# Softmax normalisation, head-output evacuation and engine balance in the attention section of the mixer schedule

A Trainium2 kernel in Tile, reviewed for correctness before it was run.

## The reference

~~~python
import math
import jax, jax.numpy as jnp
from jax import lax
import numpy as np
D_MODEL = 1024
BATCH = 1
SEQ = 256
DEPTH = 2
HEAD_DIM = 64
A_HEADS = 4
IDX_HEADS = 8
IDX_DIM = 64
DSA_TOPK_MAX = 256
DSA_IDX_SCALE = (IDX_HEADS ** -0.5) * (IDX_DIM ** -0.5)
B_HEADS = 4
MOBA_BLOCK = 256
MOBA_TOPK = 3
MOBA_Q_CHUNK = 64
C_HEADS = 8
Q_BLOCK = 128
D_FF = 2816
ROPE_THETA = 10000.0
RMS_EPS = 1e-6
A_WIDTH = A_HEADS * HEAD_DIM
B_WIDTH = B_HEADS * HEAD_DIM
C_WIDTH = C_HEADS * HEAD_DIM
MIX_WIDTH = A_WIDTH + B_WIDTH + C_WIDTH
IN_SIZES = (A_WIDTH, HEAD_DIM, HEAD_DIM, IDX_HEADS * IDX_DIM, IDX_DIM, IDX_HEADS,
            B_WIDTH, B_WIDTH, B_WIDTH,
            C_WIDTH, C_WIDTH, C_WIDTH, C_HEADS, C_WIDTH)
IN_WIDTH = sum(IN_SIZES)
kernel_name = "hybrid_dsa_moba_fox_macaron"
def rms_norm(x, g):
    xf = x.astype(jnp.float32)
    y = xf * lax.rsqrt(jnp.mean(xf * xf, axis=-1, keepdims=True) + RMS_EPS)
    return (y * g.astype(jnp.float32)).astype(x.dtype)
def rope_tables(seq, dim):
    inv = 1.0 / (ROPE_THETA ** (jnp.arange(0, dim, 2, dtype=jnp.float32) / dim))
    ang = jnp.arange(seq, dtype=jnp.float32)[:, None] * inv[None, :]
    return jnp.cos(ang), jnp.sin(ang)
def apply_rope(x, cos, sin):
    x1, x2 = jnp.split(x.astype(jnp.float32), 2, axis=-1)
    c = cos[None, :, None, :]
    s = sin[None, :, None, :]
    return jnp.concatenate([x1 * c - x2 * s, x2 * c + x1 * s], axis=-1).astype(x.dtype)
def swiglu(x, w_gate, w_up, w_down):
    return (jax.nn.silu(x @ w_gate) * (x @ w_up)) @ w_down
def dsa_attention(q, k, v, qi, ki, wi):
    B, S, H, D = q.shape
    topk = min(DSA_TOPK_MAX, S // 4)
    scale = D ** -0.5
    key_pos = jnp.arange(S)
    ki_f = ki.astype(jnp.float32)
    def block(i):
        q0 = i * Q_BLOCK
        qb = lax.dynamic_slice_in_dim(q, q0, Q_BLOCK, 1)
        qib = lax.dynamic_slice_in_dim(qi, q0, Q_BLOCK, 1).astype(jnp.float32)
        wib = lax.dynamic_slice_in_dim(wi, q0, Q_BLOCK, 1).astype(jnp.float32)
        qpos = q0 + jnp.arange(Q_BLOCK)
        causal = key_pos[None, :] <= qpos[:, None]
        idx_logits = jnp.einsum('bqhe,bse->bqhs', qib, ki_f)
        score = jnp.einsum('bqh,bqhs->bqs', wib * DSA_IDX_SCALE, jax.nn.relu(idx_logits))
        score = jnp.where(causal[None], score, -jnp.inf)
        _, sel = lax.top_k(score, topk)
        valid = sel <= qpos[None, :, None]
        kg = jax.vmap(lambda kk, ii: kk[ii])(k, sel)
        vg = jax.vmap(lambda vv, ii: vv[ii])(v, sel)
        s = jnp.einsum('bqhd,bqkd->bhqk', qb, kg).astype(jnp.float32) * scale
        s = jnp.where(valid[:, None], s, -jnp.inf)
        p = jax.nn.softmax(s, axis=-1).astype(v.dtype)
        return jnp.einsum('bhqk,bqkd->bqhd', p, vg)
    out = lax.map(block, jnp.arange(S // Q_BLOCK))
    return out.transpose(1, 0, 2, 3, 4).reshape(B, S, H * D)
def moba_attention(q, k, v):
    B, S, H, D = q.shape
    scale = D ** -0.5
    nblk = -(-S // MOBA_BLOCK)
    pad = nblk * MOBA_BLOCK - S
    kp = jnp.pad(k, ((0, 0), (0, pad), (0, 0), (0, 0)))
    vp = jnp.pad(v, ((0, 0), (0, pad), (0, 0), (0, 0)))
    kbh = kp.reshape(B, nblk, MOBA_BLOCK, H, D).transpose(0, 3, 1, 2, 4)
    vbh = vp.reshape(B, nblk, MOBA_BLOCK, H, D).transpose(0, 3, 1, 2, 4)
    kmean = jnp.mean(kbh.astype(jnp.float32), axis=3)
    n_sel = min(MOBA_TOPK, nblk - 1)
    blk_ids = jnp.arange(nblk)
    in_blk = jnp.arange(MOBA_BLOCK)
    def chunk(i):
        q0 = i * MOBA_Q_CHUNK
        own = q0 // MOBA_BLOCK
        qb = lax.dynamic_slice_in_dim(q, q0, MOBA_Q_CHUNK, 1)
        qpos = q0 + jnp.arange(MOBA_Q_CHUNK)
        k_own = lax.dynamic_index_in_dim(kbh, own, 2, keepdims=False)
        v_own = lax.dynamic_index_in_dim(vbh, own, 2, keepdims=False)
        own_pos = own * MOBA_BLOCK + in_blk
        s_own = jnp.einsum('bqhd,bhkd->bhqk', qb, k_own).astype(jnp.float32) * scale
        s_own = jnp.where((own_pos[None, :] <= qpos[:, None])[None, None], s_own, -jnp.inf)
        if n_sel == 0:
            p = jax.nn.softmax(s_own, axis=-1).astype(v.dtype)
            return jnp.einsum('bhqk,bhkd->bqhd', p, v_own)
        gate = jnp.einsum('bqhd,bhnd->bhqn', qb.astype(jnp.float32), kmean)
        gate = jnp.where((blk_ids < own)[None, None, None], gate, -jnp.inf)
        _, sel = lax.top_k(gate, n_sel)
        valid = sel < own
        gather = jax.vmap(jax.vmap(lambda kk, ii: kk[ii]))
        kg = gather(kbh, sel)
        vg = gather(vbh, sel)
        s_sel = jnp.einsum('bqhd,bhqnkd->bhqnk', qb, kg).astype(jnp.float32) * scale
        s_sel = jnp.where(valid[..., None], s_sel, -jnp.inf)
        s_sel = s_sel.reshape(B, H, MOBA_Q_CHUNK, n_sel * MOBA_BLOCK)
        p = jax.nn.softmax(jnp.concatenate([s_sel, s_own], axis=-1), axis=-1).astype(v.dtype)
        p_sel = p[..., :n_sel * MOBA_BLOCK].reshape(B, H, MOBA_Q_CHUNK, n_sel, MOBA_BLOCK)
        p_own = p[..., n_sel * MOBA_BLOCK:]
        return (jnp.einsum('bhqnk,bhqnkd->bqhd', p_sel, vg)
                + jnp.einsum('bhqk,bhkd->bqhd', p_own, v_own))
    out = lax.map(chunk, jnp.arange(S // MOBA_Q_CHUNK))
    return out.transpose(1, 0, 2, 3, 4).reshape(B, S, H * D)
def forgetting_attention(q, k, v, log_f):
    B, S, H, D = q.shape
    scale = D ** -0.5
    c = jnp.cumsum(log_f, axis=1).transpose(0, 2, 1)
    key_pos = jnp.arange(S)
    def block(i):
        q0 = i * Q_BLOCK
        qb = lax.dynamic_slice_in_dim(q, q0, Q_BLOCK, 1)
        cq = lax.dynamic_slice_in_dim(c, q0, Q_BLOCK, 2)
        qpos = q0 + jnp.arange(Q_BLOCK)
        s = jnp.einsum('bqhd,bkhd->bhqk', qb, k).astype(jnp.float32) * scale
        s = s + cq[..., None] - c[:, :, None, :]
        s = jnp.where((key_pos[None, :] <= qpos[:, None])[None, None], s, -jnp.inf)
        p = jax.nn.softmax(s, axis=-1).astype(v.dtype)
        return jnp.einsum('bhqk,bkhd->bqhd', p, v)
    out = lax.map(block, jnp.arange(S // Q_BLOCK))
    return out.transpose(1, 0, 2, 3, 4).reshape(B, S, H * D)
def hybrid_mixer(u, w_in, forget_bias, a_q_norm, a_k_norm, b_q_norm, b_k_norm,
                 c_q_norm, c_k_norm, w_out, cos, sin):
    B, S, _ = u.shape
    proj = u @ w_in
    splits = np.cumsum(np.array(IN_SIZES))[:-1].tolist()
    (aq, ak, av, iq, ik, iw, bq, bk, bv, cq, ck, cv, cf, cg) = jnp.split(proj, splits, axis=-1)
    aq = apply_rope(rms_norm(aq.reshape(B, S, A_HEADS, HEAD_DIM), a_q_norm), cos, sin)
    ak = apply_rope(rms_norm(ak.reshape(B, S, 1, HEAD_DIM), a_k_norm), cos, sin)[:, :, 0]
    iq = apply_rope(iq.reshape(B, S, IDX_HEADS, IDX_DIM), cos, sin)
    ik = apply_rope(ik.reshape(B, S, 1, IDX_DIM), cos, sin)[:, :, 0]
    o_a = dsa_attention(aq, ak, av, iq, ik, iw)
    bq = apply_rope(rms_norm(bq.reshape(B, S, B_HEADS, HEAD_DIM), b_q_norm), cos, sin)
    bk = apply_rope(rms_norm(bk.reshape(B, S, B_HEADS, HEAD_DIM), b_k_norm), cos, sin)
    o_b = moba_attention(bq, bk, bv.reshape(B, S, B_HEADS, HEAD_DIM))
    cq = rms_norm(cq.reshape(B, S, C_HEADS, HEAD_DIM), c_q_norm)
    ck = rms_norm(ck.reshape(B, S, C_HEADS, HEAD_DIM), c_k_norm)
    log_f = jax.nn.log_sigmoid(cf.astype(jnp.float32) + forget_bias.astype(jnp.float32))
    o_c = forgetting_attention(cq, ck, cv.reshape(B, S, C_HEADS, HEAD_DIM), log_f)
    o_c = o_c * jax.nn.sigmoid(cg)
    return jnp.concatenate([o_a, o_b, o_c], axis=-1) @ w_out
def setup_inputs(seed: int = 0) -> dict:
    key = jax.random.key(seed)
    ks = jax.random.split(key, 24)
    def w(k, shape, fan_in):
        return jax.random.normal(k, shape, jnp.float32) * (fan_in ** -0.5)
    def gain(k, shape):
        return 1.0 + 0.05 * jax.random.normal(k, shape, jnp.float32)
    return {
        "x": jax.random.normal(ks[0], (BATCH, SEQ, D_MODEL), jnp.float32),
        "ffn1_norm": gain(ks[1], (DEPTH, D_MODEL)),
        "ffn1_w_gate": w(ks[2], (DEPTH, D_MODEL, D_FF), D_MODEL),
        "ffn1_w_up": w(ks[3], (DEPTH, D_MODEL, D_FF), D_MODEL),
        "ffn1_w_down": w(ks[4], (DEPTH, D_FF, D_MODEL), D_FF),
        "mix_norm": gain(ks[5], (DEPTH, D_MODEL)),
        "w_in": w(ks[6], (DEPTH, D_MODEL, IN_WIDTH), D_MODEL),
        "forget_bias": jax.random.uniform(ks[7], (DEPTH, C_HEADS), jnp.float32, 1.0, 4.0),
        "a_q_norm": gain(ks[8], (DEPTH, HEAD_DIM)),
        "a_k_norm": gain(ks[9], (DEPTH, HEAD_DIM)),
        "b_q_norm": gain(ks[10], (DEPTH, HEAD_DIM)),
        "b_k_norm": gain(ks[11], (DEPTH, HEAD_DIM)),
        "c_q_norm": gain(ks[12], (DEPTH, HEAD_DIM)),
        "c_k_norm": gain(ks[13], (DEPTH, HEAD_DIM)),
        "w_out": w(ks[14], (DEPTH, MIX_WIDTH, D_MODEL), MIX_WIDTH),
        "ffn2_norm": gain(ks[15], (DEPTH, D_MODEL)),
        "ffn2_w_gate": w(ks[16], (DEPTH, D_MODEL, D_FF), D_MODEL),
        "ffn2_w_up": w(ks[17], (DEPTH, D_MODEL, D_FF), D_MODEL),
        "ffn2_w_down": w(ks[18], (DEPTH, D_FF, D_MODEL), D_FF),
    }
def reference(x, ffn1_norm, ffn1_w_gate, ffn1_w_up, ffn1_w_down, mix_norm, w_in, forget_bias,
              a_q_norm, a_k_norm, b_q_norm, b_k_norm, c_q_norm, c_k_norm, w_out,
              ffn2_norm, ffn2_w_gate, ffn2_w_up, ffn2_w_down):
    S = x.shape[1]
    cos, sin = rope_tables(S, HEAD_DIM)
    h = x
    for l in range(DEPTH):
        h = h + 0.5 * swiglu(rms_norm(h, ffn1_norm[l]), ffn1_w_gate[l], ffn1_w_up[l], ffn1_w_down[l])
        h = h + hybrid_mixer(rms_norm(h, mix_norm[l]), w_in[l], forget_bias[l],
                             a_q_norm[l], a_k_norm[l], b_q_norm[l], b_k_norm[l],
                             c_q_norm[l], c_k_norm[l], w_out[l], cos, sin)
        h = h + 0.5 * swiglu(rms_norm(h, ffn2_norm[l]), ffn2_w_gate[l], ffn2_w_up[l], ffn2_w_down[l])
    return h
_drawn_inputs = setup_inputs
def setup_inputs(seed=0):
    import zlib
    import numpy as np
    out = dict(_drawn_inputs(seed))
    spreads = {}
    factors = {'a_q_norm': 6.051,
     'a_k_norm': 5.381,
     'b_q_norm': 6.539,
     'b_k_norm': 7.018,
     'c_q_norm': 6.051,
     'c_k_norm': 5.632}
    for name, (base, spread) in spreads.items():
        noise = np.random.default_rng([zlib.crc32(name.encode()), seed]).standard_normal(out[name].shape)
        drawn = base * np.exp(spread * noise) if base else spread * noise
        out[name] = __import__('jax').numpy.asarray(drawn.astype(out[name].dtype))
    for name, factor in factors.items():
        out[name] = (out[name] * factor).astype(out[name].dtype)
    return out
~~~

## The kernel before

This version passed the check below.

Parts that the change does not touch are left out, as marked.

~~~python
import itertools
from contextlib import ExitStack
import numpy as np
import concourse.bass as bass
import concourse.tile as tile
from concourse import mybir
from concourse._compat import with_exitstack
F32 = mybir.dt.float32
F32R = mybir.dt.float32r
I32 = mybir.dt.int32
AF = mybir.ActivationFunctionType
ALU = mybir.AluOpType
AX = mybir.AxisListType
PSUM = bass.MemoryType.PSUM
P = 128
S = 256
D = 1024
KT = D // P
DFF = 2816
NF = DFF // P
DEPTH = 2
HD = 64
TOPK = 64
LATE = S - TOPK
EPS = 1e-6
NEG = -1e30
IDX_SCALE = (8 ** -0.5) * (64 ** -0.5)
RSQRT_MAGIC = 1597463007.0 - (1 << 22) - (1 << 30)
RAW_BUFS = 5
SPLIT_BUFS = 8
HID_BUFS = 6
DOWN_LAG = 4
WARM = 6
BRIDGE = 3
P_BUFS = 4
EARLY = "S j a Q q m0 e0 m1 e1 m2 e2 b0 b1 m3 j B0 B1 e3"
AC_ORDER = """
    h0 n0 d0 C n1 d1 d2 d3 T c0 F0 k0 F1 y0 y1 c1 k1 W s2 v0 v1 m4 m5 g o0 L0 o1 L1 e4 e5 s3 s4
    h1 m6 m7 n2 G4 d5 e6 e7 l q q n3 d6 d7 m8 m9 h2 h3
    F2 f3 y2 y3 s5 v2 v3 e8 e9 m10 m11 e10 e11 o2 L2 o3 L3 n4 j
    r0 r1 n5 j F4 F5 y4 y5 h4 j v4 v5 o4 o5 L4 L5 j
    p h5 h6 h7 Z r2 N p r3 p r4 p M x2 p x3 p
"""
B_TURN, A_ROPE, B_STEP, A_ROOT, A_TURN, SUMS_STEP, TOP_STEP, A_STEP = 18, 18, 20, 21.3, 28.5, 21, 15, 30
CHUNKS = [
    ("iq", [(384, 512, 0)]),
    ("ib", [(896, 328, 0), (3272, 8, 328)]),
    ("b", [(1224, 512, 0)]),
    ("a", [(0, 384, 0)]),
    ("ck", [(2248, 512, 0)]),
    ("cq", [(1736, 512, 0)]),
    ("cv", [(2760, 512, 0)]),
    ("cg", [(3280, 512, 0)]),
]
OUT_ORDER = [2, 3, 0, 1, 4, 5, 6, 7]
class Weights:
    def __init__(self, tc, raw_pool, split_pool):
        self.nc = tc.nc
        self.raw_pool, self.split_pool = raw_pool, split_pool
# ... lines 60 to 71 left out
    def issue(self):
        while self.n_dma < len(self.raws) and self.n_dma < self.n_raw_done + RAW_BUFS:
            shape, parts = self.raws[self.n_dma]
            n = shape[0] * shape[1]
            t = self.raw_pool.tile([P, 2048], F32, name="raw", tag="raw")
# ... lines 77 to 81 left out
    def load(self, raw, i):
        at, src = self.raws[raw][1][i]
        self.nc.sync.dma_start(self.raw_tiles[raw][at], src)
    def pump(self, count=1, low=None):
        for _ in range(count):
            if self.n_split - self.n_used >= SPLIT_BUFS - 1:
                return
            if self.n_split < len(self.units):
                self.high()
            if self.n_low < self.n_split - (self.n_split < len(self.units)):
                self.low(low)
    def high_tiles(self):
        raw, view, n, shape = self.units[self.n_split]
        src = view(self.raw_tiles[raw])
        h = self.split_pool.tile([P, 1024], F32R, name="wh", tag="wh")
        l = self.split_pool.tile([P, 1024], F32R, name="wl", tag="wl")
# ... lines 98 to 102 left out
        return src, hv, lv
    def high(self):
        src, hv, _ = self.high_tiles()
        self.nc.scalar.copy(hv, src)
    def low(self, engine=None):
        hv, lv = self.split_tiles[self.n_low]
        (engine or self.nc.vector).tensor_tensor(lv, self.srcs[self.n_low], hv.bitcast(F32), op=ALU.subtract)
        self.low_done()
    def low_done(self):
# ... lines 112 to 121 left out
    def take(self):
        while self.n_low <= self.n_used:
            self.low()
        r = self.split_tiles.pop(self.n_used)
        self.n_used += 1
        return r
@with_exitstack
def kernel_body(ctx: ExitStack, tc: tile.TileContext, x, ffn1_norm, ffn1_w_gate, ffn1_w_up, ffn1_w_down,
# ... lines 130 to 132 left out
    cp = ctx.enter_context(tc.tile_pool(name="cp", bufs=1))
    raw_pool = ctx.enter_context(tc.tile_pool(name="raw", bufs=RAW_BUFS))
    split_pool = ctx.enter_context(tc.tile_pool(name="split", bufs=SPLIT_BUFS))
    xp = ctx.enter_context(tc.tile_pool(name="xp", bufs=1))
    hp = ctx.enter_context(tc.tile_pool(name="hp", bufs=HID_BUFS))
    tp = ctx.enter_context(tc.tile_pool(name="tp", bufs=9))
    sm = ctx.enter_context(tc.tile_pool(name="sm", bufs=4))
    at = ctx.enter_context(tc.tile_pool(name="at", bufs=1))
    pp = ctx.enter_context(tc.tile_pool(name="pp", bufs=4))
    psum = ctx.enter_context(tc.tile_pool(name="psum", bufs=4, space=PSUM))
    dp = ctx.enter_context(tc.tile_pool(name="dp", bufs=1, space=bass.MemoryType.DRAM))
    ctx.enter_context(tc.manual_schedule())
    V, A, G, T = nc.vector, nc.scalar, nc.gpsimd, nc.tensor
    def bank(tag):
        return psum.tile([P, 512], F32, name="ps_" + tag, tag=tag)
    def turn(ps, i, src):
        for e, b in enumerate(ps):
            r = slice(64 * e, 64 * e + 64)
            T.transpose(b[:, 64 * i:64 * i + 64], src[r], ident[r, r])
    def turned(ps, dst, copies):
        for e, copy in enumerate(copies):
            d = dst[..., 64 * e:64 * e + 64]
            n = 64
# ... lines 156 to 160 left out
            else:
                src = src.rearrange("p (a b j) -> p a b j", a=d.shape[1], j=64)
            copy(d, src)
    def by_block(ap):
        return ap.rearrange("p h (t c) -> p (h t) c", c=P)
    def tmp(n):
        return tp.tile([P, 512], F32, name="tmp", tag="tmp")[:, :n]
    trunk = xp.tile([P, 2, D], F32, name="trunk")
    cst = cp.tile([P, 3 * P + 2 * LATE], F32, name="cst")
    ident = cp.tile([P, P], F32, name="ident")
    rows, more_rows = tmp(P)[:16], tmp(P)[:32]
    gT = cp.tile([P, 48], F32, name="gT")
    def load_gains(to, g, eng):
        eng.dma_start(to, g.rearrange("l (k p) -> (l k) p", p=P))
    def turn_gains():
        ps = bank("gu")
        T.transpose(ps[:, :16], rows, ident[:16, :16])
        V.tensor_copy(gT[:, 0:16], ps[:, :16])
    ones = cp.tile([P, P], F32, name="ones")
    G.memset(ones, 1.0)
    minus_half = cp.tile([P, 32], F32, name="minus_half")
# ... lines 182 to 188 left out
    load_gains(rows, ffn1_norm, nc.scalar)
    A.activation(tmp(P), ones, AF.Exp)
    def head_gains(l):
        gb = at.tile([P, 4, HD], F32, name="gb", tag="sg")
        for i, g in enumerate((a_q_norm, a_k_norm, b_q_norm, b_k_norm)):
            nc.sync.dma_start(gb[:, i], bass.AP(tensor=g.tensor, offset=g.offset + l * HD, ap=[[0, P], [1, HD]]))
        return gb
    W = Weights(tc, raw_pool, split_pool)
    def add_ffn(wg, wu, wd, first=False):
        gsrc, usrc, dsrc = (w.rearrange("(k p) c -> p k c", p=P) for w in (wg, wu, wd))
        rid = {}
        def half(kind, i):
            j = i // 2
            if (kind, j) not in rid:
                if kind == "d":
                    rid[kind, j] = W.add_raw((2, D), [(np.s_[:], dsrc[:, 2 * j:2 * j + 2, :])])
# ... lines 205 to 213 left out
            if kind == "d":
                W.add_unit(rid[kind, j], lambda r, o=o: r[:, o:o + 1, :], D, 1)
            elif first and j == 0:
                W.add_unit(rid[kind, j], lambda r, o=o: r[:, 4 * o:4 * o + 4], D, 4)
# ... lines 218 to 266 left out
    fb = cp.tile([P, DEPTH, 8], F32, name="fb")
    gc = cp.tile([P, 2, DEPTH], F32, name="gc")
# ... lines 269 to 278 left out
    causal = cp.tile([P, 3 * P], F32, name="causal")
    cqa = [at.tile([P, 8, HD], F32, name=f"cqa{t}", tag=f"cqa{t}") for t in range(2)]
    cka = [at.tile([P, 8, HD], F32, name=f"cka{t}", tag=f"cka{t}") for t in range(2)]
    va = [at.tile([P, 8, HD], F32, name=f"va{t}", tag=f"va{t}") for t in range(2)]
    lf = at.tile([P, 2, 8], F32, name="lf", tag="lf")
    sums_of = dp.tile([8, S], F32, name="sums_of")
    vA = [at.tile([P, HD], F32, name=f"vA{t}", tag=f"vA{t}") for t in range(2)]
    vB = [at.tile([P, 4, HD], F32, name=f"vB{t}", tag=f"vB{t}") for t in range(2)]
# ... lines 287 to 292 left out
    def rsqrt(dst, src, per, n, tag):
        y = sm.tile([P, 32], F32, name="y_" + tag, tag="y_" + tag, bufs=1)[:, :n]
# ... lines 295 to 297 left out
    class Norm:
        def __init__(self, which, l):
            self.col = 16 * which + 8 * l
            self.x = xp.tile([P, KT, 2, S], F32R, name="xhl", tag="xhl")
            self.h, self.l = self.x[:, :, 0], self.x[:, :, 1]
            self.ss = sm.tile([P, 4], F32, name="ss4", tag="ss4")
        def high(self, m, src):
            A.activation(self.h[:, m], src, AF.Copy, scale=gT[:, self.col + m:self.col + m + 1])
        def low(self, m, src):
            V.scalar_tensor_tensor(self.l[:, m], src, gT[:, self.col + m:self.col + m + 1],
                                   self.h[:, m].bitcast(F32), op0=ALU.mult, op1=ALU.subtract)
        def turn(self, mp, tag="acc"):
            ps = bank(tag).rearrange("p (m s) -> p m s", m=2)
            for t in range(2):
# ... lines 312 to 326 left out
        def sums(self):
            a = sm.tile([P, 2], F32, name="msq", tag="msq")
            V.tensor_tensor(a, self.ss[:, 0:2], self.ss[:, 2:4], op=ALU.add)
            self.r = rsqrt(a, a, 1.0 / D, 2, "n")
        def broadcast(self, more=False):
# ... lines 332 to 336 left out
            self.rb = xp.tile([P, S], F32, name="rb", tag="rb")
# ... lines 338 to 349 left out
    def ffn(norm, nxt, aside=None, first=False):
# ... lines 351 to 370 left out
        class Pair:
            def __init__(self, ws=None):
                self.ws = ws or [[[v[:, k] for k in range(KT)] for v in W.take()] for _ in range(2)]
                self.ps = [bank("gu").rearrange("p (a b) -> p a b", a=2) for _ in range(2)]
            def wide(self, ks):
                for w, ps in zip(self.ws, self.ps):
                    for k in ks:
# ... lines 378 to 382 left out
            def swapped(self, between):
# ... lines 384 to 390 left out
                return self.ps
            def both(self, ks=range(KT)):
                self.wide(ks)
                self.narrow(ks)
                return self.ps
        def summed(ps):
# ... lines 397 to 399 left out
            return o
        def gated(t_):
            V.tensor_tensor(t_, t_, norm.rb, op=ALU.mult)
            th = tmp(S)
            A.activation(th, t_, AF.Tanh, scale=0.5)
            return t_, th
        def hidden(f, t_, th, u, pumps=1):
            late = f >= NF - 2
            V.tensor_tensor(t_, u, t_, op=ALU.mult)
            hh = hp.tile([P, S], F32R, name="hh", tag="hh")
            hl = hp.tile([P, S], F32R, name="hl", tag="hl")
# ... lines 411 to 420 left out
        def opening():
            low = [W.high_tiles() for _ in range(2)]
            p0, p1 = (Pair([[[v[:, k, f * P:(f + 1) * P] for k in range(4)] for v in (h, l)] for _, h, l in low])
                      for f in range(2))
            def split(i, m, high, E):
                src, h, l = low[i]
                ks = slice(2 * m, 2 * m + 2)
                high(h[:, ks], src[:, ks])
                E.tensor_tensor(l[:, ks], src[:, ks], h[:, ks].bitcast(F32), op=ALU.subtract)
            def wide(i, k):
                for p in (p0, p1):
                    mm(p.ps[i], p.ws[i][0][k], norm.x[:, k], k == 0, False)
            def narrow(i, k):
                for p in (p0, p1):
                    mm(p.ps[i][:, 0], p.ws[i][1][k], norm.h[:, k], False, False)
            def turn(mp):
                ps = []
                for m in (2 * mp, 2 * mp + 1):
# ... lines 439 to 567 left out
    tab = at.tile([P, 4, 2, 2, HD], F32, name="tab")
    gq = at.tile([P, HD], F32, name="gq")
# ... lines 570 to 580 left out
    def mixer(l, norm, nxt):
# ... lines 582 to 592 left out
        def rope(x, ta, tb, E=G):
            n = x.shape[1]
            bc = lambda a: a[:, None, :].to_broadcast([P, n, a.shape[1]])
            b = tp.tile([P, S], F32, name="swapped", tag="swapped", bufs=2)
# ... lines 597 to 613 left out
        def minus(rs, n, tag):
            m = sm.tile([P, 32], F32, name="minus_" + tag, tag="minus_" + tag, bufs=1)[:, :n]
            G.tensor_scalar(m, rs, -1.0, None, op0=ALU.mult)
            return m
        def evac(dst, ps, t, scale=None):
            A.activation(dst, ps, AF.Copy, scale=norm.r[:, t:t + 1])
        def products(bs, cols, q, k, start):
            for e, b in enumerate(bs):
                rows_ = slice(HD * e, HD * (e + 1))
                mm(b[:, cols], q[rows_], k[rows_], start, True)
        st = {}
        def index_queries():
            ps = [bank("gu")[:, :2 * LATE].rearrange("p (a s) -> p a s", a=2) for _ in range(4)]
            qs = [hp.tile([P, S], F32, name="iqr", tag="hl")[:, :LATE] for _ in range(4)]
            iqT = st["iqT"] = at.tile([P, 4, S], F32, name="iqT", tag="kT")
# ... lines 629 to 661 left out
        def post_ib(ps):
            ss = sm.tile([P, 2, 4], F32, name="ssbq", tag="ss")
            st["iw"] = at.tile([P, 2, 8], F32, name="iw", tag="iw")
            fg = at.tile([P, 2, 8], F32, name="fg", tag="fg")
            la = at.tile([P, 2, 8], F32, name="la", tag="la")
            small = [at.tile([P, 80], F32, name=f"ix{t}", tag=f"ix{t}") for t in range(2)]
            rot = [hp.tile([P, S], F32, name="bqr", tag="hl") for _ in range(2)]
            ikd = [at.tile([P, 2, HD], F32, name=f"ikd{t}", tag=f"kd{t}") for t in range(2)]
# ... lines 670 to 700 left out
            st["ikT"] = at.tile([P, 1, S], F32, name="ikT", tag="qs")
# ... lines 702 to 706 left out
            at_step(10, turn_ik)
            def index(t, before=None):
                n = P * (t + 1)
                per = 4 // (t + 1)
# ... lines 711 to 714 left out
                for j in range(4):
                    i = j % per
                    products(bs[j // per], slice(i * n, (i + 1) * n), st["iqT"][:, j, t * P:(t + 1) * P],
                             st["ikT"][:, 0, :n], i == 0)
                sc = st["score"][t]
                for g, pair in enumerate(bs):
                    rl = [tmp(512) for _ in pair]
                    if before:
                        before()
# ... lines 724 to 730 left out
            def index_begin():
                st["score"] = [at.tile([P, P * (t + 1)], F32, name=f"score{t}", tag=f"score{t}") for t in range(2)]
                st["cmask"] = [causal[:, 0:P], causal[:, P:]]
            at_step(10, index_begin)
            at_step(11, lambda: index(1))
            st["index"] = index
            def topk(t):
                m8 = sm.tile([P, 8], F32, name="m8", tag="m8")
                V.max(out=m8, in_=st["score"][t])
                V.match_replace(out=st["score"][t], in_to_replace=m8, in_values=st["score"][t], imm_value=-3e38)
            def amask_begin():
                st["amask"] = at.tile([P, 4 * P], F32, name="amask", tag="amask")
# ... lines 743 to 752 left out
            for r in range(TOPK // 8):
                at_step(TOP_STEP + 2 * r, lambda: topk(1))
                at_step(TOP_STEP + 4 + 1.4 * r, lambda: topk(0))
            def cumsum():
                b = bank("acc")[:8, :S]
                for t in range(2):
                    T.transpose(b[:, t * P:(t + 1) * P], lf[:, t], ident)
                st["sums"] = tmp(S)[:8]
                V.tensor_tensor_scan(st["sums"], ones[:8, 0:1].to_broadcast([8, S]), b, 0.0, op0=ALU.mult,
                                     op1=ALU.subtract)
            def sums_out():
                nc.sync.dma_start(sums_of, st["sums"])
            def sums_in():
                low, high = (at.tile([P, 4, 2, P], F32, name="later" + k, tag=k) for k in ("kT", "later"))
                first = tab.rearrange("p a b t d -> p (a b t d)").rearrange("p (h c) -> p h c", c=P)
                st["later"], st["first"] = (low, high), first
                src = sums_of
                for dst, h, n in ((first, 0, P), (low, 0, S), (high, 4, S)):
                    to = dst.rearrange("p h b c -> p h (b c)") if n == S else dst
                    k = to.shape[1]
# ... lines 773 to 777 left out
        def causal_part(i):
            x = st["first"][:, 2 * i:2 * i + 4] if i % 2 == 0 else st["later"][i // 2][:, :, 1]
            mask = st["amask"][:, None, 3 * P:].to_broadcast([P, 4, P])
            G.tensor_tensor(x, x, mask, op=ALU.add)
        def late_causal(_):
            A.copy(st["amask"][:, 3 * P:], causal[:, 0:P])
            for i in range(2, 4):
                causal_part(i)
        def post_a(ps):
            ss = sm.tile([P, 2, 5], F32, name="ssa", tag="ss")
            rot = [hp.tile([P, S], F32, name="aqr", tag="hl") for _ in range(2)]
            ak = [at.tile([P, 1, HD], F32, name=f"ak{t}", tag=f"ak{t}") for t in range(2)]
            akd = [at.tile([P, 2, HD], F32, name=f"akd{t}", tag=f"kd{t}") for t in range(2)]
# ... lines 791 to 799 left out
            for t in range(2):
                at_step(A_ROPE + t, lambda t=t: a_rope(t))
            def a_norm():
                for t in range(2):
# ... lines 804 to 809 left out
            def a_turn():
                st["aT"] = at.tile([P, 3, S], F32, name="aT", tag="qs")
                for dst, xs in ((st["aT"][:, 0:2], [[r[:, P * j:P * (j + 1)] for r in rot] for j in range(2)]),
                                (st["aT"][:, 2:3], [[d.rearrange("p a b -> p (a b)") for d in akd]])):
                    ps = bank("acc")[:, :S * len(xs)]
                    for j, x in enumerate(xs):
                        for t in range(2):
                            T.transpose(ps[:, S * j + P * t:S * j + P * (t + 1)], x[t], ident)
                    A.copy(dst, ps.rearrange("p (j s) -> p j s", s=S))
            at_step(A_TURN, a_turn)
        def post_b(ps):
            ss = sm.tile([P, 2, 4], F32, name="ssbk", tag="ss")
            rot = [hp.tile([P, S], F32, name="bkr", tag="hl") for _ in range(2)]
# ... lines 823 to 835 left out
            def bk_turn():
                bT = st["bT"] = at.tile([P, 4, S], F32, name="bT", tag="later")
                ps = [bank("acc") for _ in range(2)]
                for j in range(2):
                    for i, x in enumerate((st["bq"], rot)):
                        for t in range(2):
                            turn(ps, 4 * j + 2 * i + t, x[t][:, j * P:(j + 1) * P])
                def out():
                    for j in range(2):
                        turned([p[:, S * j:S * (j + 1)] for p in ps], by_block(bT[:, 2 * j:2 * j + 2]), (A.copy,) * 2)
                st["index"](0, out)
            at_step(13, bk_norm)
            at_step(B_TURN - 0.2, bk_turn)
            def qk_b(kind, h):
                return st["bT"][:, h // 2 * 2], st["bT"][:, h // 2 * 2 + 1]
            st["B"] = run_heads([("B", h) for h in range(4)], qk_b, lambda i, fn: at_step(B_STEP + i, fn))
        c_ss = at.tile([P, 2, 2, 8], F32, name="c_ss", tag="c_ss")
        def c_sums(i, dst, ps, when):
            sq = []
            for t in range(2):
                evac(dst[t], heads(ps[t], 8), t)
                sq.append(squares(ps[t], t, 8))
            def sums():
                for t in range(2):
                    square_sums(c_ss[:, i, t], sq[t])
                rs = head_rs(c_ss[:, i].rearrange("p t h -> p (t h)"), 16, "ck" if i == 0 else "cq")
                for t in range(2):
                    scale_heads(dst[t], dst[t], rs[:, 8 * t:8 * t + 8])
            at_step(when, sums)
        def post_ck(ps):
            c_sums(0, cka, ps, 20.3)
        def post_cq(ps):
            c_sums(1, cqa, ps, 25)
        def post_cv(ps):
            for t in range(2):
                evac(va[t], heads(ps[t], 8), t)
        def post_cg(ps):
            st["cg"] = ps
        def half_root():
            st["hr"] = sm.tile([P, 2], F32, name="hr", tag="hr")
            V.tensor_scalar(st["hr"], norm.r, 0.5, None, op0=ALU.mult)
        at_step(5, half_root)
        def tanh():
            ps, hr = st.pop("cg"), st["hr"]
            sg = at.tile([P, 2, 512], F32, name="sg", tag="sg")
            for t in range(2):
                A.activation(sg[:, t], ps[t], AF.Tanh, scale=hr[:, t:t + 1])
            st["sg"] = sg
            for _ in range(2):
                bank("gu")
        def run_heads(hs, qk, emit=None):
            pj, pt, op, sums, bs, wide, flipped, gated, high = {}, {}, {}, {}, {}, {}, {}, {}, {}
            divided = range(4)
            blocks = ((slice(0, P), slice(0, P), slice(0, P)), (slice(P, 3 * P), slice(P, S), slice(0, S)))
            tag = "acc" if emit else "gu"
            def scores(p):
                kind, h = hs[2 * p]
                q, k = qk(kind, h)
                pair = bs[2 * p], bs[2 * p + 1] = [bank("gu" if kind == "C" or kind == "A" and p else "acc") for _ in range(2)]
                for cols, qs, ks in blocks:
                    products(pair, cols, q[:, qs], k[:, ks], cols.start == 0)
            def masks(i):
                kind, h = hs[i]
                b = bs.pop(i)
                cols = slice(0, P), slice(P, 3 * P)
                if kind == "C":
                    mask = st["first"][:, h], st["later"][h // 4][:, h % 4].rearrange("p b c -> p (b c)")
                else:
                    mask = [(st["amask"] if kind == "A" else causal)[:, c] for c in cols]
                s = tmp(3 * P)
                nm = sm.tile([P, 2], F32, name="nm", tag="nm")
                for t, c in enumerate(cols):
                    scale = -1.0
                    if kind != "C":
                        col = (5 * t if kind == "A" else 4 * t) + h
                        scale = st["r" + kind.lower()][:, col:col + 1]
                    V.tensor_tensor_reduce(s[:, c], b[:, c], mask[t], scale, 3e38, op0=ALU.add, op1=ALU.min,
                                           accum_out=nm[:, t:t + 1])
                pj[i] = (s, nm)
            def exps(i):
                s, nm = pj[i]
                p = pp.tile([P, 3 * P], F32, name="p", tag="p", bufs=P_BUFS)
                if i // 2 not in sums:
                    sums[i // 2] = sm.tile([P, 2, 2], F32, name="sums", tag="ri")
                for t, c in enumerate((slice(0, P), slice(P, 3 * P))):
                    A.activation(p[:, c], s[:, c], AF.Exp, bias=nm[:, t:t + 1], scale=-1.0,
                                 accum_out=sums[i // 2][:, t, i % 2:i % 2 + 1])
                pj[i] = p
            def roots(p):
                r = sums[p]
                V.reciprocal(r, r)
                if p in divided:
                    return
                wide[p] = tmp(S).rearrange("p (t e d) -> p t e d", t=2, e=2)
                (G if emit else V).tensor_copy(wide[p], r[:, :, :, None].to_broadcast([P, 2, 2, HD]))
            def divide(i, eng=A):
                for t, c in enumerate((slice(0, P), slice(P, 3 * P))):
                    x, r = pj[i][:, c], sums[i // 2][:, t, i % 2:i % 2 + 1]
                    if eng is A:
                        A.activation(x, x, AF.Copy, scale=r)
                    else:
                        eng.tensor_scalar(x, x, r, None, op0=ALU.mult)
            def flip(p, ps=None):
                ps = flipped[p] = ps or [bank(tag) for _ in range(2)]
                for e in range(2):
                    x = pj.pop(2 * p + e)
                    for j in range(3):
                        turn(ps, 3 * e + j, x[:, j * P:(j + 1) * P])
                if p in wide:
                    r = wide.pop(p).rearrange("p t e d -> p t (e d)")
                    for t in range(2):
                        turn(ps, 6 + t, r[:, t])
            def spread(p):
                both = pp.tile([P, 8, P], F32, name="pT", tag="pT", bufs=2)
                kind, h = hs[2 * p]
                turned(flipped.pop(p), both[:, :6] if p in divided else both,
                       (V.tensor_copy, A.copy))
                pt[p] = [both[:, 3 * e:3 * e + 3].rearrange("p a b -> p (a b)") for e in range(2)]
                gated[p] = both[:, 6:8].rearrange("p a b -> p (a b)")
                if kind == "C":
                    o = st["gate"][:, h // 2]
                    if p not in divided:
                        o = tmp(S)
                        G.tensor_tensor(o, gated[p], st["gate"][:, h // 2], op=ALU.mult)
                    gated[p] = o
            def values(p, b=None):
                kind, h = hs[2 * p]
                b = op[p] = bank(tag)[:, :S] if b is None else b
                ds = pt.pop(p)
                for t in range(2):
                    qs = slice(t * P, S)
                    for j, d in enumerate(ds):
                        v = vA[t] if kind == "A" else (vB if kind == "B" else va)[t][:, h + j]
                        mm(b[HD * j:HD * (j + 1), qs], v, d[:, 2 * t * P:2 * P + t * P], t == 0, t == 1)
            def outT(p):
                kind, h = hs[2 * p]
                k = dict(A=0, B=2, C=4)[kind] + h // 2
                b, r, o = op.pop(p), gated.pop(p), tmp(S)
                if kind != "C":
                    o = b
                else:
                    V.tensor_tensor(o, b, r, op=ALU.mult)
                if k < 6:
                    hh = hp.tile([P, S], F32R, name="oh", tag="hh")
                    hl = hp.tile([P, S], F32R, name="ol", tag="hl")
                else:
                    both = tp.tile([P, 512], F32R, name="ohl", tag="tmp")
                    hh, hl = both[:, :S], both[:, S:]
                A.copy(hh, o)
                oT[k] = (hh, hl)
                high[p] = hl, o, hh, G if 4 <= k < 6 else V
            def low(p):
                hl, o, hh, eng = high.pop(p)
                eng.tensor_tensor(hl, o, hh.bitcast(F32), op=ALU.subtract)
            if emit is None:
                return scores, masks, exps, roots, divide, flip, spread, values, outT, low
            for fn, whens in ((scores, (-2.1, -2.1)), (masks, (-0.4, 0.5, 1.5, 2.5)), (exps, (0.25, 1.25, 2.8, 2.9)),
                              (roots, (1.45, 3.0)), (divide, (1.6, 1.7)), (lambda i: divide(2 + i, G), (3.1, 3.2))):
                for i, when in enumerate(whens):
                    emit(when, lambda fn=fn, i=i: fn(i))
            return values, outT, low, flip, spread
        def qk_ac(kind, h):
            if kind == "A":
                return st["aT"][:, h // 2], st["aT"][:, 2]
            return late_sb[:, 0, h // 2], late_sb[:, 1, h // 2]
        hs = [("A", h) for h in range(4)] + [("C", h) for h in range(8)]
        scores, masks, exps, roots, divide, flip, spread, values, outT, low = run_heads(hs, qk_ac)
        def c_T(ps, src, g, at):
            flat = [x.rearrange("p h d -> p (h d)") for x in src]
            for j in range(2):
                for t in range(2):
                    turn(ps, at + 2 * j + t, flat[t][:, (2 * g + j) * P:(2 * g + j + 1) * P])
        def both_scores(_):
            b_values, _, _, b_flip, b_spread = st["B"]
            for fn in (b_flip, b_spread):
                for p in range(2):
                    fn(p)
            for p in (1, 0):
                scores(p)
            st["keys"] = [bank("acc") for _ in range(2)]
            c_T(st["keys"], cka, 0, 0)
            for p in range(2):
                b_values(p, st["keys"][p][:, S:])
        todo = dict(S=both_scores, D=divide, d=lambda i: divide(i, V), G=lambda i: divide(i, G), s=scores, m=masks, e=exps, n=roots, F=flip, y=spread, v=values, o=outT, L=low,
                    Q=lambda _: W.high(), q=lambda _: W.high(), j=lambda _: W.low(),
                    b=lambda p: st["B"][1](p), B=lambda p: st["B"][2](p), T=lambda _: tanh(), W=late_causal,
                    a=lambda _: st["mask"]())
        def do(text):
            for word in text.split():
                todo[word[0]](int(word[1:] or 0))
        at_step(A_STEP, lambda: do(EARLY))
        oT = {}
        posts = dict(ib=post_ib, a=post_a, b=post_b, ck=post_ck, cq=post_cq, cv=post_cv, cg=post_cg)
        index_queries()
        for name, cols in CHUNKS[1:]:
            n = sum(c[1] for c in cols)
            ps = [bank("gu") for _ in range(2)]
            for u in range(4):
                w = W.take()
                for kk in range(2):
                    k = 2 * u + kk
                    for t in range(2):
                        ts = slice(t * P, (t + 1) * P)
# ... lines 1039 to 1044 left out
                if step[0] == A_STEP - 1:
                    W.high()
            posts[name](ps)
            if step[0] == 8:
# ... lines 1049 to 1053 left out
        late_sb = xp.tile([P, 3, 4, S], F32, name="cT", tag="xhl")
        st["gate"] = late_sb[:, 2]
        after = {}
        first = W.n_used
        def left(j):
            for q in range(2):
                tokens(acc[q], q, oT[OUT_ORDER[j]], W.unit(first + j), j == 0, j == 7)
        def right(j):
            w = W.take()
            for q in range(2, 4):
                tokens(acc[q], q, oT[OUT_ORDER[j]], w, j == 0, j == 7)
        def last_right(q):
            if q == 2:
                after["units"] = [W.take() for _ in range(3)]
            for j, w in zip(range(5, 8), after["units"]):
                tokens(acc[q], q, oT[OUT_ORDER[j]], w, False, j == 7)
            residual(q, acc[q], 1.0)
        def c_out(i, g, at):
            d = late_sb[:, i, 2 * g:2 * g + 2].rearrange("p h (t c) -> p (h t) c", c=P)
            for e in range(2):
                to = d[..., HD * e:HD * (e + 1)]
                src = acc[2 + e][:, 64 * at:64 * at + S].rearrange("p (b j) -> p b j", j=HD)
                if i:
                    (A.copy if e else V.tensor_copy)(to, src)
                elif e:
                    A.activation(to, src, AF.Copy, scale=gc[:, 0, l:l + 1])
                else:
                    V.tensor_scalar(to, src, gc[:, 0, l:l + 1], None, op0=ALU.mult)
        def first_keys(_):
            c_out(1, 0, 0)
# ... lines 1084 to 1091 left out
        def gate_T(_):
            for j in range(4):
                for t in range(2):
                    turn(acc[2:], 2 * j + t, st["sg"][:, t, j * P:(j + 1) * P])
        def gate_out(_):
            turned(acc[2:], by_block(late_sb[:, 2]),
                   (lambda d, src: V.tensor_scalar(d, src, 0.5, 0.5, op0=ALU.mult, op1=ALU.add),
                    lambda d, src: A.activation(d, src, AF.Copy, bias=0.5, scale=0.5)))
        def residuals(_):
            for q in range(2):
                residual(q, acc[q], 1.0)
            after["norm"] = nxt()
        def norm_T(_):
            after["ps"] = [after["norm"].turn(i, "gu") for i in range(2)]
        def norm_out(_):
            n, ps = after["norm"], after["ps"]
            for m in range(4):
                n.high(m, ps[m // 2][:, m % 2])
            for m in range(4):
                n.low(m, ps[m // 2][:, m % 2])
            for t in range(2):
                n.squares(t, 0)
        todo.update(f=lambda p: flip(p, acc[2:]), c=turns_c, k=outs_c, C=first_keys, g=gate_T, l=gate_out, h=left, r=right, x=last_right,
                    p=lambda _: W.pump(), Z=residuals, N=norm_T, M=norm_out)
        do(AC_ORDER)
        W.pump()
        return after["norm"]
    def before_mixer(l):
        if l == 0:
            V.memset(causal[:, P:2 * P], 0.0)
            for t in range(2):
                V.tensor_scalar(causal[:, 2 * t * P:(2 * t + 1) * P], future, NEG, None, op0=ALU.mult)
            V.tensor_tensor(gc[:, 0], gc[:, 0], gc[:, 1], op=ALU.mult)
            V.tensor_scalar(gc[:, 0], gc[:, 0], HD ** -0.5, None, op0=ALU.mult)
        mixer_tables(l)
    warm = bank("gu")
    def warm_up(n, begin=False):
        for i in range(n):
            mm(warm[:, :P], ones, ones, begin and i == 0, i == n - 1)
    warm_up(WARM, True)
    norm = Norm(0, 0)
    turn_gains()
    for l in range(DEPTH):
        norm = ffn(norm, lambda: Norm(1, l), lambda: before_mixer(l), l == 0)
        norm = mixer(l, norm, lambda: Norm(2, l))
        norm = ffn(norm, (lambda: Norm(0, l + 1)) if l + 1 < DEPTH else None)
_INS = ["x", "ffn1_norm", "ffn1_w_gate", "ffn1_w_up", "ffn1_w_down", "mix_norm", "w_in", "forget_bias",
        "a_q_norm", "a_k_norm", "b_q_norm", "b_k_norm", "c_q_norm", "c_k_norm", "w_out",
        "ffn2_norm", "ffn2_w_gate", "ffn2_w_up", "ffn2_w_down"]
def _constants(np):
    inv = (1.0 / np.power(10000.0, np.arange(0, HD, 2, dtype=np.float64) / HD)).astype(np.float32)
    ang = np.arange(S, dtype=np.float32)[:, None] * inv[None, :]
    c, s = np.cos(ang), np.sin(ang)
    rot = np.concatenate([c, c, -s, s], axis=1).astype(np.float32).reshape(2, P, P)
    i = np.arange(P)
    late = np.concatenate([np.concatenate([c, c, c, c], axis=1).T, np.concatenate([s, -s, s, -s], axis=1).T], axis=0)
    late = late.reshape(2, P, S)[:, :, TOPK:].transpose(1, 0, 2).reshape(P, 2 * LATE)
    return np.ascontiguousarray(np.concatenate([i[None, :] > i[:, None], rot[0], rot[1], late], axis=1),
                                dtype=np.float32)
def kernel(**inputs):
    import numpy as np
    import concourse.bacc as bacc
    from concourse.bass_utils import run_bass_kernel_spmd
    nc = bacc.Bacc("TRN2", target_bir_lowering=False, num_devices=1, dynamic_dma_scratch_size=1024)
    arrays, args = {}, []
    for name in _INS + ["const"]:
        a = _constants(np) if name == "const" else np.ascontiguousarray(inputs[name])
        arrays[f"in_{name}_dram"] = a
        args.append(nc.dram_tensor(f"in_{name}_dram", a.shape, mybir.dt.from_np(a.dtype),
                                   kind="ExternalInput").ap())
    args.append(nc.dram_tensor("out_0_dram", (1, S, D), F32, kind="ExternalOutput").ap())
# ... lines 1163 to 1167 left out
~~~

## The change

All A and C heads now divide their probabilities by the softmax sum before the transposes. This removes the path that widened the reciprocals, transposed them beside the probabilities and folded them into the gate for the last two pairs. Work is spread over the engines: a divide can be shared between Vector and GpSimd, two weight-residual subtractions move to GpSimd, and the last two pairs' transposes are evacuated by Scalar alone. The rounding copy of a head output becomes a step of its own (`cast`), so that one of them can be issued later in the hand-written order.

~~~diff
--- before.py
+++ after.py
@@ -34,12 +34,12 @@
 BRIDGE = 3
 P_BUFS = 4
 EARLY = "S j a Q q m0 e0 m1 e1 m2 e2 b0 b1 m3 j B0 B1 e3"
 AC_ORDER = """
-    h0 n0 d0 C n1 d1 d2 d3 T c0 F0 k0 F1 y0 y1 c1 k1 W s2 v0 v1 m4 m5 g o0 L0 o1 L1 e4 e5 s3 s4
-    h1 m6 m7 n2 G4 d5 e6 e7 l q q n3 d6 d7 m8 m9 h2 h3
-    F2 f3 y2 y3 s5 v2 v3 e8 e9 m10 m11 e10 e11 o2 L2 o3 L3 n4 j
-    r0 r1 n5 j F4 F5 y4 y5 h4 j v4 v5 o4 o5 L4 L5 j
+    h0 n0 d0 C n1 d1 d2 H3 T J c0 F0 k0 F1 y0 y1 c1 k1 W s2 v0 v1 m4 m5 g o0 L0 o1 L1 e4 e5 s3 s4
+    h1 m6 m7 n2 G4 d5 e6 e7 l q q n3 d6 H7 J m8 m9 h2 h3
+    F2 f3 y2 y3 s5 v2 v3 e8 e9 m10 m11 e10 e11 o2 n4 H8 d9 O3 n5 d10 D11 L2 j j
+    r0 r1 F4 F5 Y4 Y5 K3 L3 h4 v4 v5 o4 o5 L4 L5
     p h5 h6 h7 Z r2 N p r3 p r4 p M x2 p x3 p
 """
 B_TURN, A_ROPE, B_STEP, A_ROOT, A_TURN, SUMS_STEP, TOP_STEP, A_STEP = 18, 18, 20, 21.3, 28.5, 21, 15, 30
 CHUNKS = [
@@ -883,10 +883,9 @@
             st["sg"] = sg
             for _ in range(2):
                 bank("gu")
         def run_heads(hs, qk, emit=None):
-            pj, pt, op, sums, bs, wide, flipped, gated, high = {}, {}, {}, {}, {}, {}, {}, {}, {}
-            divided = range(4)
+            pj, pt, op, sums, bs, flipped, high = {}, {}, {}, {}, {}, {}, {}
             blocks = ((slice(0, P), slice(0, P), slice(0, P)), (slice(P, 3 * P), slice(P, S), slice(0, S)))
             tag = "acc" if emit else "gu"
             def scores(p):
                 kind, h = hs[2 * p]
@@ -923,16 +922,14 @@
                 pj[i] = p
             def roots(p):
                 r = sums[p]
                 V.reciprocal(r, r)
-                if p in divided:
-                    return
-                wide[p] = tmp(S).rearrange("p (t e d) -> p t e d", t=2, e=2)
-                (G if emit else V).tensor_copy(wide[p], r[:, :, :, None].to_broadcast([P, 2, 2, HD]))
             def divide(i, eng=A):
                 for t, c in enumerate((slice(0, P), slice(P, 3 * P))):
                     x, r = pj[i][:, c], sums[i // 2][:, t, i % 2:i % 2 + 1]
-                    if eng is A:
+                    if eng is None:
+                        (G if t else V).tensor_scalar(x, x, r, None, op0=ALU.mult)
+                    elif eng is A:
                         A.activation(x, x, AF.Copy, scale=r)
                     else:
                         eng.tensor_scalar(x, x, r, None, op0=ALU.mult)
             def flip(p, ps=None):
@@ -940,25 +937,13 @@
                 for e in range(2):
                     x = pj.pop(2 * p + e)
                     for j in range(3):
                         turn(ps, 3 * e + j, x[:, j * P:(j + 1) * P])
-                if p in wide:
-                    r = wide.pop(p).rearrange("p t e d -> p t (e d)")
-                    for t in range(2):
-                        turn(ps, 6 + t, r[:, t])
-            def spread(p):
-                both = pp.tile([P, 8, P], F32, name="pT", tag="pT", bufs=2)
+            def spread(p, copies=(V.tensor_copy, A.copy)):
+                both = pp.tile([P, 6, P], F32, name="pT", tag="pT", bufs=2)
                 kind, h = hs[2 * p]
-                turned(flipped.pop(p), both[:, :6] if p in divided else both,
-                       (V.tensor_copy, A.copy))
+                turned(flipped.pop(p), both, copies)
                 pt[p] = [both[:, 3 * e:3 * e + 3].rearrange("p a b -> p (a b)") for e in range(2)]
-                gated[p] = both[:, 6:8].rearrange("p a b -> p (a b)")
-                if kind == "C":
-                    o = st["gate"][:, h // 2]
-                    if p not in divided:
-                        o = tmp(S)
-                        G.tensor_tensor(o, gated[p], st["gate"][:, h // 2], op=ALU.mult)
-                    gated[p] = o
             def values(p, b=None):
                 kind, h = hs[2 * p]
                 b = op[p] = bank(tag)[:, :S] if b is None else b
                 ds = pt.pop(p)
@@ -966,30 +951,34 @@
                     qs = slice(t * P, S)
                     for j, d in enumerate(ds):
                         v = vA[t] if kind == "A" else (vB if kind == "B" else va)[t][:, h + j]
                         mm(b[HD * j:HD * (j + 1), qs], v, d[:, 2 * t * P:2 * P + t * P], t == 0, t == 1)
-            def outT(p):
+            def outT(p, now=True):
                 kind, h = hs[2 * p]
                 k = dict(A=0, B=2, C=4)[kind] + h // 2
-                b, r, o = op.pop(p), gated.pop(p), tmp(S)
+                b, o = op.pop(p), tmp(S)
                 if kind != "C":
                     o = b
                 else:
-                    V.tensor_tensor(o, b, r, op=ALU.mult)
+                    V.tensor_tensor(o, b, st["gate"][:, h // 2], op=ALU.mult)
                 if k < 6:
                     hh = hp.tile([P, S], F32R, name="oh", tag="hh")
                     hl = hp.tile([P, S], F32R, name="ol", tag="hl")
                 else:
                     both = tp.tile([P, 512], F32R, name="ohl", tag="tmp")
                     hh, hl = both[:, :S], both[:, S:]
+                oT[k] = (hh, hl)
+                high[p] = hl, o, hh
+                if now:
+                    cast(p)
+            def cast(p):
+                _, o, hh = high[p]
                 A.copy(hh, o)
-                oT[k] = (hh, hl)
-                high[p] = hl, o, hh, G if 4 <= k < 6 else V
             def low(p):
-                hl, o, hh, eng = high.pop(p)
-                eng.tensor_tensor(hl, o, hh.bitcast(F32), op=ALU.subtract)
+                hl, o, hh = high.pop(p)
+                V.tensor_tensor(hl, o, hh.bitcast(F32), op=ALU.subtract)
             if emit is None:
-                return scores, masks, exps, roots, divide, flip, spread, values, outT, low
+                return scores, masks, exps, roots, divide, flip, spread, values, outT, low, cast
             for fn, whens in ((scores, (-2.1, -2.1)), (masks, (-0.4, 0.5, 1.5, 2.5)), (exps, (0.25, 1.25, 2.8, 2.9)),
                               (roots, (1.45, 3.0)), (divide, (1.6, 1.7)), (lambda i: divide(2 + i, G), (3.1, 3.2))):
                 for i, when in enumerate(whens):
                     emit(when, lambda fn=fn, i=i: fn(i))
@@ -998,9 +987,9 @@
             if kind == "A":
                 return st["aT"][:, h // 2], st["aT"][:, 2]
             return late_sb[:, 0, h // 2], late_sb[:, 1, h // 2]
         hs = [("A", h) for h in range(4)] + [("C", h) for h in range(8)]
-        scores, masks, exps, roots, divide, flip, spread, values, outT, low = run_heads(hs, qk_ac)
+        scores, masks, exps, roots, divide, flip, spread, values, outT, low, cast = run_heads(hs, qk_ac)
         def c_T(ps, src, g, at):
             flat = [x.rearrange("p h d -> p (h d)") for x in src]
             for j in range(2):
                 for t in range(2):
@@ -1015,10 +1004,11 @@
             st["keys"] = [bank("acc") for _ in range(2)]
             c_T(st["keys"], cka, 0, 0)
             for p in range(2):
                 b_values(p, st["keys"][p][:, S:])
-        todo = dict(S=both_scores, D=divide, d=lambda i: divide(i, V), G=lambda i: divide(i, G), s=scores, m=masks, e=exps, n=roots, F=flip, y=spread, v=values, o=outT, L=low,
-                    Q=lambda _: W.high(), q=lambda _: W.high(), j=lambda _: W.low(),
+        todo = dict(S=both_scores, D=divide, d=lambda i: divide(i, V), G=lambda i: divide(i, G), H=lambda i: divide(i, None), s=scores, m=masks, e=exps, n=roots, F=flip, y=spread, v=values, o=outT, O=lambda p: outT(p, False), K=cast, L=low,
+                    Y=lambda p: spread(p, (A.copy, A.copy)),
+                    Q=lambda _: W.high(), q=lambda _: W.high(), j=lambda _: W.low(), J=lambda _: W.low(G),
                     b=lambda p: st["B"][1](p), B=lambda p: st["B"][2](p), T=lambda _: tanh(), W=late_causal,
                     a=lambda _: st["mask"]())
         def do(text):
             for word in text.split():
~~~

## The check

The check is the build for the chip, then a run in the instruction-level simulator with its race detector on. The run must end, and the outputs must be finite and agree with the reference within bounds. The ways it can end:

A. it passes
B. a data race: two accesses to the same memory (SBUF, PSUM or DRAM) that nothing orders, a PSUM bank conflict among them
C. a semaphore race: a wait that different increments can meet, or an increment or clear that is not ordered with a wait and can change what the wait sees
D. deadlock or hang: instructions wait on each other for ever, whether the build finds the cycle, the simulator stops, or the run times out
E. NaN or inf turns up in an output or on the way
F. wrong values: finite, but they differ from the reference by more than the check allows
G. a read of memory that was never written or still holds another tile's data, or an access out of bounds
H. the build refuses the kernel: no space, an operand or instruction that the hardware rules do not allow, or a check of the builder such as low-precision accumulation
I. the chip stops the program with an error

## The review, before the run

**Normalisation coverage.** With `divided` and `wide` gone, every head must be divided exactly once, after its pair's reciprocal and before its flip.
- Pair 0: `n0 d0 … n1 d1`, then `F0`.
- Pair 1: `n1 … d2 H3`, then `F1`.
- Pair 2: `n2 G4 d5`, then `F2`.
- Pair 3: `n3 d6 H7`, then `f3`.
- Pair 4: `e8 e9 … n4 H8 d9`, then `F4`.
- Pair 5: `e10 e11 … n5 d10 D11`, then `F5`.

No head is missed or divided twice. `divide(i, None)` gives columns 0:128 to Vector and 128:384 to GpSimd, which are disjoint SBUF ranges. The B run already divided both its pairs through `emit`, so its numbers do not change. Dividing before the value matmul changes only rounding.

**Transpose tile.** `both` is now `[P, 6, P]`. The two flips fill six 64-column blocks per bank, and `turned` formerly received `both[:, :6]`, the same shape. Nothing reads the dropped rows 6:8, because `gated` is gone and `outT` reads `st["gate"][:, h // 2]` directly. That is one PSUM operand and one SBUF operand on Vector. The gate is written by `l`, before `o2`. It lives in the `xhl` slot until `o5`, and the new norm first writes that slot at `M`, later.

**Delayed cast.** `O3` runs the gating multiply, so the PSUM bank of `v3` is released there and not at `K3`. `oT[5]` and `high[3]` are set at `O3`; `K3` writes `hh`, then `L3` reads it and pops. The first consumer of `oT[5]` is `h5`, on the next line. `high[p]` is set before `if now: cast(p)`, so the immediate path also works, including B's `b0 b1`. First writes of `hl` stay in order (`L2`, `L3`). No other `hh` tile is first written between `O3` and `K3`. There are six `hh` tiles (b0, b1, o0 to o3) against `HID_BUFS = 6`, as before.

**The `tmp` slots (9).** The widened reciprocals and the gate products are gone. The outputs of `o2` and `O3` live longer, to `L2` and `L3`. After `L3`, `o4` and `o5` add two outputs and two `ohl` tiles. That is four of nine.

**PSUM `gu` (4 banks).** At `F4`/`F5` the earlier holders are the `s5` pair, freed by `m10 m11`, and `v2`/`v3`, freed by `o2`/`O3`. All those reads precede. `v4 v5` need banks that `Y4 Y5` have emptied. `pT` has two slots, freed by `v2 v3`. Probability tiles number four, and `F2 f3` precede `e8`.

**Weight residuals.** This place deserves the least trust, because `unit`, `low_done` and part of the step loop are not shown. The old order had four `j` after two `q`; the new one has `J`, `q q`, `J`, `j j`. The totals match. If the count of highs minus lows entering `AC_ORDER` is L, the old order needed L + 2 − 4 ≥ 0, so L ≥ 2. The new sequence starting from L = 2 is 1, 3, 2, 1, 0, never negative.

An earlier low first writes a `wl` slot earlier. The slot's previous unit, eight back, was consumed before the section began, and the matching `wh` slot has already been taken. `W.low(G)` reads the raw tile and the high part, both SBUF. The Trainium skill page "PSUM — Partial Sum Buffer" forbids GpSimd any PSUM access, and the new GpSimd work (`J` and half of `H`) touches none. `low(p)` moves to Vector, which may read the PSUM output of A and B heads.

**Ordering.** Every new dependency points backwards in the hand order, so it adds no cross-engine cycle. Tile derives the semaphores from the accesses, and in-place divides and split-engine writes are ordinary tracked accesses.

**Python wiring.** Keys H, O, K, Y and J collide neither inside `dict(...)` nor with `todo.update` (lower-case `k` stays `outs_c`). `run_heads` returns eleven names and eleven are unpacked. The B return tuple is unchanged.

Chances: A 90%, B 2%, C 0.5%, D 3%, E 0.5%, F 1.5%, G 1%, H 1%, I 0.5%.

Forecast: A

## The result

The version passed the check. It also gave the right result on a Trainium2 chip.

## Which parts matter

Each of these was run through the same check:

- the change without its part at lines 38 to 41 (from `h0 n0 d0 C n1 d1 d2 d3 T c0 F0 k0 F1 y0 y1 c1 k1 W s2 v0 v1 m4 m5 g o0`) of the kernel before: gave wrong values ("output 0 (1, 256, 1024): relative error 1.348e-01 (under 2e-2 is asked for); farthest at (0, 194, 215): 2.083294153213501 for -0.14493399858474731")
- the change without its part at lines 887 to 930 (from `pj, pt, op, sums, bs, wide, flipped, gated, high = {}, {}, {}, {}, {},`) of the kernel before: passed the check

## Why

The risk is that the change removes one way of normalising four probability tiles' worth of C heads and must put another in its place. Before, pairs 4 and 5 (C heads 4 to 7) were normalised late: `roots` filled `wide[p]`, `flip` transposed it, and `spread` multiplied it into the gate. Now `outT` multiplies by `st["gate"][:, h // 2]` alone, so heads 8 to 11 of `hs` must be divided by words in `AC_ORDER`.

**Coverage.** The new lines hold `n4 H8 d9` and `n5 d10 D11`, each pair after its `V.reciprocal` and before `F4 F5`. `H8` covers columns 0:128 on Vector and 128:384 on GpSimd, so no column is skipped or multiplied twice. The old order holds no divide for heads 8 to 11. A run decides this: the change with the old order lines gave wrong values, "relative error 1.348e-01". With `bias=nm` each row's largest exponential is about 1, so the undivided sums lie between about 1 and 256. That is why the outputs are wrong but finite.

That run put back all four lines together. Naming the four missing divides as the cause is a reading, though the only one the printed code offers.

**The widened reciprocals.** The run that kept the old head of `run_heads` and the old `roots` passed. There `roots` still writes a `tmp` tile for pairs 4 and 5 that nothing reads. So removing it is tidying; correctness does not rest on it, and the `tmp` slots have room for it.

**The delayed cast.** `O3` multiplies out of PSUM and records `oT[5]` and `high[3]`; `K3` writes `hh`; `L3` reads `hh` and pops the entry. The code order is `O3`, `K3`, `L3`, and `h5` comes on the next line. Putting `L3` before `K3` would make Vector read a tile not yet written, and `K3` would then look up an entry of `high` that `L3` had popped, a Python KeyError while the kernel is built (not run).

**Banks.** `F4 F5` need all four `gu` banks. The holders before them are the two of `s5`, last read by `m10 m11`, and those of `v2 v3`, last read by `o2 O3`. All four readers come earlier. `v4 v5` then reuse banks that `Y4 Y5` have read. Deferring the multiply as well as the cast past `F5` would have left one bank held at that point (not run).

**Probability, sum and `hh` slots.** `e8` to `e11` need the four `p` slots, and `F2 f3` end the last readers of `e4` to `e7` first. The sums tile of a pair now lives until its last divide; `ri` has four slots, and pair 5 reuses that of pair 1, last read by `H3`. Six `hh` tiles (two B, two A, two C) fit `HID_BUFS = 6`, and none is first written between `O3` and `K3`.

**Weight residuals.** The old lines hold four `j`; the new ones hold `J`, `J` and `j j`. The pass shows that the earlier positions are legal; the margin depends on counts partly in lines left out.

Not settled: whether any of `J`, `Y`, `K` or the split divide is needed, since none was removed alone, and whether the balance is faster, since no time is shown.

## On a chip

The version also gave the right result on a Trainium2 chip, so for that run the simulator's pass is borne out. Speed stays open: the Trainium skill page "SBUF — State Buffer" describes the port pair shared by Vector and GpSimd as an exclusive lock, so the two halves of an `H` divide may block each other, and no timing is shown.

## The review in hindsight

The forecast of A was right. The deciding step was the list under "Normalisation coverage", which followed every head from its pair's reciprocal through one divide to its flip, including `n4 H8 d9` and `n5 d10 D11`. The run with the old order lines tests that point, and it fails with wrong values.

One remark was inexact. "`low(p)` moves to Vector, which may read the PSUM output of A and B heads" describes the wrong outputs. The old `G if 4 <= k < 6 else V` already gave A and B to Vector; only k = 4 and 5 moved, and there `o` is an SBUF `tmp` tile. The conclusion stands. The review called the weight residuals the least trusted place; no run isolates them, and the pass agrees with its count.

## What to carry to other kernels

When a change removes a late correction, such as a normaliser folded into a gate, list every item that depended on it and find the word that now does the work. Here the new code with the old schedule stayed finite and was wrong by 13%, so only the comparison with the reference caught it. When a hand-written order drives the code, review the order string and the functions as one change. A write that nothing reads any more did no harm here, as the second run shows, though it still takes a slot; look hardest at what must be added.
